# A change to a kernel

A Trainium2 kernel in Tile for eight cores. Each change is traced through the code before it is run; then its result is given, and at the end why.

## The inputs

From the reference program:

~~~python
D_MODEL = 1024
BATCH = 1
SEQ = 512
DEPTH = 2
D_MIX = D_MODEL
SB_HEAD_DIM = 64
SB_HEADS = (D_MIX // 2) // SB_HEAD_DIM
SB_WIDTH = SB_HEADS * SB_HEAD_DIM
SB_BLOCK = 128
GLA_HEADS = 4
GLA_DV = (D_MIX // 2) // GLA_HEADS
GLA_DK = GLA_DV // 2
GLA_K_WIDTH = GLA_HEADS * GLA_DK
GLA_V_WIDTH = GLA_HEADS * GLA_DV
GLA_RANK = 16
GLA_GATE_NORM = 16.0
GLA_CHUNK = 64
D_IN_PROJ = 3 * SB_WIDTH + 2 * GLA_K_WIDTH + 2 * GLA_V_WIDTH + GLA_RANK
N_GROUPS = 4
EXPERTS_PER_GROUP = 8
TOP_K_IN_GROUP = 2
D_EXPERT = 256
N_MOD = 6
EPS = 1e-6
kernel_name = "hybrid_sb_gla_hmoe_adaln"
_drawn_inputs = setup_float32
def setup_float32(seed: int = 0) -> dict:
    key = jax.random.key(0)
    ks = jax.random.split(key, 20)
    f32 = jnp.float32
    nrm = lambda k, shape, s: jax.random.normal(k, shape, f32) * s
    L, D = DEPTH, D_MODEL
    return {
        "x": nrm(ks[0], (BATCH, SEQ, D), 1.0),
        "c": nrm(ks[1], (BATCH, D), 1.0),
        "w_ada": nrm(ks[2], (L, D, N_MOD * D), 0.5 * D ** -0.5),
        "b_ada": nrm(ks[3], (L, N_MOD * D), 0.02),
        "norm_mix": 1.0 + nrm(ks[4], (L, D), 0.02),
        "norm_ffn": 1.0 + nrm(ks[5], (L, D), 0.02),
        "w_in": nrm(ks[6], (L, D, D_IN_PROJ), D ** -0.5),
        "w_gk2": nrm(ks[7], (L, GLA_RANK, GLA_K_WIDTH), GLA_RANK ** -0.5),
        "b_gk": 2.0 + nrm(ks[8], (L, GLA_K_WIDTH), 0.1),
        "q_gain": 1.0 + nrm(ks[9], (L, SB_HEAD_DIM), 0.02),
        "k_gain": 1.0 + nrm(ks[10], (L, SB_HEAD_DIM), 0.02),
        "gla_gain": 1.0 + nrm(ks[11], (L, GLA_DV), 0.02),
        "w_out": nrm(ks[12], (L, D_MIX, D), D_MIX ** -0.5),
        "w_router_grp": nrm(ks[13], (L, D, N_GROUPS), D ** -0.5),
        "b_router_grp": nrm(ks[14], (L, N_GROUPS), 0.01),
        "w_router_exp": nrm(ks[15], (L, D, N_GROUPS * EXPERTS_PER_GROUP), D ** -0.5),
        "b_router_exp": nrm(ks[16], (L, N_GROUPS * EXPERTS_PER_GROUP), 0.01),
        "w_gate": nrm(ks[17], (L, N_GROUPS, EXPERTS_PER_GROUP, D, D_EXPERT), D ** -0.5),
        "w_up": nrm(ks[18], (L, N_GROUPS, EXPERTS_PER_GROUP, D, D_EXPERT), D ** -0.5),
        "w_down": nrm(ks[19], (L, N_GROUPS, EXPERTS_PER_GROUP, D_EXPERT, D), D_EXPERT ** -0.5),
    }
def setup_float32(seed=0):
    import zlib
    import numpy as np
    out = dict(_drawn_inputs(seed))
    spreads = {}
    factors = {'norm_mix': 4.057,
     'norm_ffn': 3.149,
     'b_gk': 3.142,
     'q_gain': 8.0,
     'k_gain': 7.466,
     'gla_gain': 7.547,
     'b_router_grp': 5.635,
     'b_router_exp': 4.292}
    for name, (base, spread) in spreads.items():
        noise = np.random.default_rng([zlib.crc32(name.encode()), seed]).standard_normal(out[name].shape)
        drawn = base * np.exp(spread * noise) if base else spread * noise
        out[name] = __import__('jax').numpy.asarray(drawn.astype(out[name].dtype))
    for name, factor in factors.items():
        out[name] = (out[name] * factor).astype(out[name].dtype)
    return out
def setup_inputs():
    return {k: jnp.asarray(v).astype(jnp.bfloat16) for k, v in setup_float32(0).items()}
~~~

## The kernel

This version passes the check below. Parts that the changes do not touch are left out, as marked.

~~~python
import numpy as np
from concourse import mybir, bass
from concourse.kernels.custom_comms.mesh import (
    tile_mesh_allgather_device,
    tile_mesh_alltoall_device,
)
F32 = mybir.dt.float32
F16 = mybir.dt.float16
BF = mybir.dt.bfloat16
I32 = mybir.dt.int32
ACT = mybir.ActivationFunctionType
OP = mybir.AluOpType
AX = mybir.AxisListType
GROUPS = [list(range(8))]
# ... lines 15 to 27 left out
def _tables():
    i = np.arange(128)
    a, b = i[:, None], i[None, :]
    same = (a // 64) == (b // 64)
    parts = {
        "ident": (a == b) * 1.0,
# ... lines 34 to 51 left out
def kernel(tc, ins, outs):
    nc = tc.nc
    ve, te, gp, sy = nc.vector, nc.tensor, nc.gpsimd, nc.sync
# ... lines 55 to 58 left out
    ) as pp, tc.manual_schedule(
        engines={mybir.EngineType.PE, mybir.EngineType.Activation, mybir.EngineType.DVE}
    ):
        def ps(dt=F32):
            n = 512 if dt == F32 else 1024
            return pp.tile([128, n], dt, name="ps", tag="ps")
        def after(later, earlier, sync=True):
            cls = mybir.DependencyClass.Sync if sync else mybir.DependencyClass.NoSync
            tc.add_manual_dep(
                later.ins, earlier.ins.name, mybir.DependencyInfo(cls, mybir.DependencyReason.DATA), reason="gate"
            )
        sc = nc.scalar
        act_set = sc.preload_act_table_set
        def warm(n, dep=None):
            p = ps()
            for i in range(n):
# ... lines 75 to 90 stand in the diff
        pv = ve.partition_id()
        act_set("natural_log_exp_and_others")
        wz = pool.tile([128, 512], F16, name="wz")
        ve.memset(wz[:], 0.0)
        cb = pool.tile([128, 1], BF, name="cb")
        sy.dma_start(out=cb[:], in_=ins["c"][0].rearrange("(p o) -> p o", o=1))
        wa = [pool.tile([128, 6144], BF, name=f"wa{l}", tag=f"tW{l}") for l in range(2)]
        sy.dma_start(out=wa[0][:, 0:2048], in_=ins["w_ada"][0][:, 0:2048])
        tab = pool.tile([128, tab_np.shape[1]], F16, name="tab")
        sy.dma_start(out=tab[:, 0:128], in_=table[:, 0:128])
        T = {k: tab[:, o : o + n] for k, (o, n) in off.items()}
        xb = pool.tile([128, 4, 1024], BF, name="xb", tag="tC")
        xr = ins["x"][0].rearrange("(t p) d -> p t d", p=128)
        for t in range(4):
            sy.dma_start(out=xb[:, t], in_=xr[:, t])
        vecs = pool.tile([128, 128], BF, name="vecs")
# ... lines 107 to 118 left out
        gqk = [pool.tile([128, 2, 64], BF, name=f"gqk{l}") for l in range(2)]
        small = [pool.tile([128, 68], BF, name=f"small{l}") for l in range(2)]
        wrf = [pool.tile([128, 8, 36], BF, name=f"wrf{l}") for l in range(2)]
        brr = [pool.tile([1, 36], BF, name=f"brr{l}") for l in range(2)]
        def load_win(l):
            wi[l] = pool.tile([128, 8, 528], BF, name=f"wi{l}", tag="wi")
# ... lines 125 to 138 left out
            for k0 in (0, 4):
                for o, s, n in cols:
                    kk = slice(k0, k0 + 4)
# ... lines 142 to 163 left out
        def load_wout(l):
            wo[l] = pool.tile([128, 8, 128], BF, name=f"wo{l}", tag="wo")
# ... lines 166 to 170 left out
        def load_exp(l, gate=None):
            wgu[l] = pool.tile([128, 4, 8, 512], BF, name=f"wgu{l}", tag="wgu")
            wd[l] = pool.tile([128, 4, 2, 1024], BF, name=f"wd{l}", tag="wd")
# ... lines 174 to 188 left out
        gp.tensor_copy(idf[:], T["ident"])
        idb = pool.tile([128, 128], BF, name="idb")
        gp.tensor_copy(idb[:], T["ident"])
        tricf = pool.tile([128, 258], F32, name="tricf")
        gp.tensor_copy(tricf[:, 0:128], T["tric"])
        gp.tensor_copy(tricf[:, 128:256], T["suffc"])
        gp.tensor_copy(tricf[:, 256:258], T["chunk"])
# ... lines 196 to 199 left out
        def rsqrt(out, in_, n, tmp):
            ve.tensor_scalar(tmp, in_, 1.0 / n, EPS, op0=OP.mult, op1=OP.add)
# ... lines 202 to 206 left out
        ve.tensor_scalar(csg[:, 0:1], csg[:, 0:1], 1.0, None, op0=OP.add)
# ... lines 208 to 214 left out
        def gemv(name, jobs, dsts):
            n = len(jobs)
            p = ps()
            for i, (l, j) in enumerate(jobs):
# ... lines 219 to 223 left out
            def send():
                ve.tensor_reduce(
                    mp[:], p[:, 0 : 2 * n].rearrange("p (n t) -> p n t", t=2), axis=AX.X, op=OP.add
                )
                tile_mesh_allgather_device(tc, mg[:], mp[:], "R p f -> S p R f", replica_groups=GROUPS)
            def finish():
                ms = pool.tile([128, n], F32, name=f"ms{name}")
                got = ve.tensor_reduce(ms[:], mg[:].rearrange("p r f -> p f r"), axis=AX.X, op=OP.add)
                o = 0
                for l, j0, j1 in dsts:
                    w = j1 - j0
                    ve.tensor_tensor(mods[:, l, j0:j1], ms[:, o : o + w], vT2[:, l, j0:j1], op=OP.add)
                    o += w
                return got
            return send, finish
        sendA, finA = gemv("A", [(0, j) for j in range(16)], [(0, 0, 16)])
        sendA()
        pvv = ps(BF)
        te.transpose(pvv[:, 0:128], vecs[:], idb[:])
        ve.tensor_copy(vT[:], pvv[:, 0:128])
        xTb = pool.tile([128, 8, 512], BF, name="xTb", tag="wd")
# ... lines 245 to 248 left out
        for t in range(4):
            p = ps(BF)
            for k in range(8):
                te.transpose(p[:, k * 128 : (k + 1) * 128], xb[:, t, k * 128 : (k + 1) * 128], idb[:])
            pxs.append(p)
        for ts in ((0, 1), (2, 3)):
            for t in ts:
                if t < 2:
                    sqj = wk.tile([128, 1024], BF, name="sqj", tag="f2k", bufs=2)
                    sc.activation(sqj[:], xb[:, t], ACT.Square, accum_out=ss0[:, t : t + 1])
            for t in ts:
                (ve.tensor_copy if t % 2 == 0 else sc.copy)(
# ... lines 261 to 266 left out
        def fullgain(dst, l, sc_chunk, nrm):
            ve.scalar_tensor_tensor(
# ... lines 269 to 272 left out
                op0=OP.add,
# ... lines 274 to 276 left out
        after(sy.dma_start(out=wa[0][:, 2048:6144], in_=ins["w_ada"][0][:, 2048:6144]), gotA)
# ... lines 278 to 295 left out
        def shift_copy(sr):
            s16 = wk.tile([2, 2, 528], F16, name="sr")
            cp = ve.tensor_copy if not srn else sc.copy
# ... lines 299 to 302 left out
            sr0s.append(s16)
            srn.append(1)
        def shift_bcast():
            s16 = sr0s.pop()
            pb_, pc = ps(), ps()
            for i in range(2):
                te.matmul(pb_[:], ones16[0:2, :], s16[:, i, 0:512], start=i == 0, stop=i == 1)
            for i in range(2):
                te.matmul(pc[:, 0:16], ones16[0:2, :], s16[:, i, 512:528], start=i == 0, stop=i == 1)
            sc.copy(shw[:, 0:512], pb_[:])
            sc.copy(shw[:, 512:528], pc[:, 0:16])
# ... lines 314 to 319 left out
        for l in range(2):
            g_ = pool.tile([128, 64], F32, name=f"ggb{l}")
            ggb.append(g_)
# ... lines 323 to 332 left out
        def evac1(t, pb, plr, rs):
            ve.scalar_tensor_tensor(
                p1[:, t, 0:512], pb[t][:], rs[:, t : t + 1], shw[:, 0:512], op0=OP.mult, op1=OP.add
# ... lines 336 to 338 left out
            for h in range(2):
                sc.activation(
                    sqk[:],
                    p1[:, t, h * 64 : h * 64 + 64],
                    ACT.Square,
# ... lines 344 to 348 left out
        def evac_lr(plr, rs):
            for t in range(4):
                ve.scalar_tensor_tensor(
                    lrf[:, t],
                    plr[:, t * 16 : t * 16 + 16],
                    rs[:, t : t + 1],
                    shw[:, 512:528],
                    op0=OP.mult,
                    op1=OP.add,
# ... lines 358 to 361 left out
        hhi = pool.tile([128, 8, 512], F16, name="hhi", tag="tA")
# ... lines 363 to 368 left out
        xT = pool.tile([128, 512], F32, name="xT")
        ve.tensor_copy(xT[:].unsqueeze(1), xTb[:, bass.ds(pv, 1), :])
        for t in (2, 3):
            sqj = wk.tile([128, 1024], BF, name="sqj", tag="f2k", bufs=2)
            sc.activation(sqj[:], xb[:, t], ACT.Square, accum_out=ss0[:, t : t + 1])
# ... lines 374 to 376 left out
        def proj0(k, t):
            for i, h in enumerate((hhi, hlo)):
# ... lines 379 to 393 left out
        shift_bcast()
# ... lines 395 to 402 left out
        own = pool.tile([128, 2, 6], F32, name="own")
        ownG = pool.tile([128, 2, 2], F32, name="ownG")
        cst = pool.tile([128, 2, 36], F32, name="cst")
        wrof = pool.tile([128, 2, 36], BF, name="wrof")
        idb1 = pool.tile([128, 1], BF, name="idb1")
        gp.memset(idb1[:], 1.0)
        sf2 = pool.tile([128, 2, 8, 2], F16, name="sf2")
        def router_const(l):
# ... lines 411 to 421 left out
            sc.copy(cst[:, l], p[:, 0:36])
        def mods_send():
            send, finB[0] = gemv(
# ... lines 425 to 428 left out
            return send
        def mods_finish():
            finB[0]()
            fullgain(Gm, 1, 1, 48)
            for l in range(2):
                fullgain(Gf, l, 4, 56)
            for l in range(2):
                ve.tensor_copy(
                    own[:, l, :].unsqueeze(2),
                    mods[:, l].rearrange("p (c d) -> p c d", c=6)[:, :, bass.ds(pv, 1)],
                )
                ve.tensor_copy(ownG[:, l, 0:1], Gm[:, l, bass.ds(pv, 1)])
                ve.tensor_copy(ownG[:, l, 1:2], Gf[:, l, bass.ds(pv, 1)])
            for l in range(2):
                ve.tensor_copy(wrof[:, l], wrf[l][:, bass.ds(pv, 1), :].rearrange("p a b -> p (a b)"))
                ve.tensor_copy(sf2[:, l, :, 0], mods[:, l, 24:32])
                ve.tensor_tensor(sf2[:, l, :, 1], mods[:, l, 24:32], sf2[:, l, :, 0], op=OP.subtract)
            load_win(1)
# ... lines 447 to 452 stand in the diff
                    ve.tensor_scalar(iot[:], iot[:], float(CAP), None, op0=OP.add)
                    with tc.For_i(0, 4, 1) as e:
                        oh = wk.tile([128, 4, CAP], F16, name="ohx", tag="az", bufs=3)
                        ve.tensor_tensor(
                            oh[:],
                            iot[:].unsqueeze(1).to_broadcast([128, 4, CAP]),
                            posm[:]
                            .rearrange("p (t e) -> p t e", t=4)[:, :, bass.ds(e, 1)]
                            .to_broadcast([128, 4, CAP]),
                            op=OP.is_equal,
                        )
                        pw = wk.tile([128, 4, CAP], F16, name="pwx", tag="az", bufs=3)
                        ve.tensor_tensor(
                            pw[:], oh[:], cmb[:, :, bass.ds(e, 1)].to_broadcast([128, 4, CAP]), op=OP.mult
                        )
                        ve.tensor_tensor(
                            oh[:], oh[:], rs[:].unsqueeze(2).to_broadcast([128, 4, CAP]), op=OP.mult
# ... lines 470 to 476 stand in the diff
                                    oh[:, t],
                                    rT[:, 4 * n : 4 * n + 4, t * 128 : (t + 1) * 128],
                                    start=t == 0,
# ... lines 480 to 486 stand in the diff
                            )
                        xg = wk.tile([128, 8, CAP], F16, name="xgx", tag="az", bufs=3)
                        ve.tensor_tensor(
                            xg[:],
                            p[:, 0:512].rearrange("p (k s) -> p k s", k=8),
# ... lines 492 to 498 stand in the diff
                                xg[:, k],
                                wgu[l][:, bass.ds(e, 1), k].rearrange("p a n -> p (a n)"),
                                start=k == 0,
                                stop=k == 7,
                            )
                        si = wk.tile([64, 256], F32, name="six", tag="si", bufs=2)
# ... lines 505 to 511 stand in the diff
                            )
                        aT = wk.tile([128, 2, 64], F16, name="aTx", tag="aT", bufs=2)
# ... lines 514 to 520 stand in the diff
                                    aT[:, f],
                                    wd[l][:, bass.ds(e, 1), f, n * 512 : (n + 1) * 512].rearrange(
                                        "p a n -> p (a n)"
                                    ),
                                    start=f == 0,
# ... lines 526 to 538 stand in the diff
                                pst[:, h * 256 : h * 256 + 256],
                                start=True,
                                stop=True,
                            )
                            ve.tensor_tensor(ysend[:, h, k], ysend[:, h, k], p[:, 0:256], op=OP.add)
        for l in range(2):
            DT = F32 if l == 0 else F16
            idn = idf[:] if l == 0 else T["ident"]
            if l == 1:
                ly[0] = 1
                rs1 = pool.tile([128, 4], F32, name="rs1")
                ss = pool.tile([128, 4], F32, name="ss1")
                got = ve.tensor_reduce(ss[:], ssg[:].rearrange("p r f -> p f r"), axis=AX.X, op=OP.add)
                rsqrt(rs1[:], ss[:], 1024.0, ss[:])
                gains(1, got)
                load_exp(1, got)
# ... lines 555 to 557 left out
                for t in range(4):
                    for k in range(8):
                        lh = rA[:, t // 2, k, (t % 2) * 128 : (t % 2) * 128 + 128]
# ... lines 561 to 573 left out
            if l == 0:
                ngains = []
                for i in range(2):
                    ng_ = pool.tile([128, 1], F32, name=f"ngain{i}")
                    ngains.append(ng_)
# ... lines 579 to 591 left out
            for t in range(4):
                te.transpose(pl[0:64, t * 128 : (t + 1) * 128], lr2[:, t], T["ident"])
            lrT = wk.tile([64, 512], F16, name="lrT")
            sc.copy(lrT[:], pl[0:64, 0:512])
# ... lines 596 to 599 left out
            if l == 0:
# ... lines 601 to 603 left out
                sc.copy(K2[:, :, 0:64], kn)
                ve.tensor_tensor(qn, p1[:, :, 0:64], rkv[:, :, 0:1].to_broadcast([128, 4, 64]), op=OP.mult)
                sc.copy(Q2[:, :, 0:64], qn)
# ... lines 607 to 634 left out
            if l == 0:
                for t in range(4):
                    te.transpose(pk[:, t * 128 : (t + 1) * 128], K2[:, t], T["ident"])
                for t in range(4):
                    te.transpose(pq[:, t * 128 : (t + 1) * 128], Q2[:, t, 0:128], T["ident"])
                for t in range(4):
                    te.transpose(pq[0:64, 512 + t * 128 : 512 + (t + 1) * 128], Q2[:, t, 128:192], T["ident"])
# ... lines 642 to 645 left out
                sc.copy(qT[0:64, 512:1024], pq[0:64, 512:1024])
            else:
                for t in range(4):
                    te.transpose(pk[0:64, t * 128 : (t + 1) * 128], qkn[:, t, 64:128], T["ident"])
                for t in range(4):
                    te.transpose(pq[0:64, t * 128 : (t + 1) * 128], qkn[:, t, 0:64], T["ident"])
# ... lines 652 to 656 left out
            tA_, tB_, tC_ = (
                (tricf[:, 0:128], tricf[:, 128:256], tricf[:, 256:258])
                if l == 0
                else (T["tric"], T["suffc"], T["chunk"])
# ... lines 661 to 663 left out
            def score(i):
                n, parts = banks[i]
                z = ps()
                for kb, o in parts:
                    zr = z[:, o : o + 512 - kb * 128]
                    kc = slice(kb * 128, (kb + 1) * 128)
# ... lines 670 to 674 left out
                zs.append(z)
            azs = []
            def clamp(i):
# ... lines 678 to 680 left out
                azs.append(az)
# ... lines 682 to 687 left out
            def spmax_a(i):
                n = banks[i][0]
                sp = pool.tile([128, 512], F16, name=f"sp{i}_{l}", tag=f"sp{i}")
                ve.scalar_tensor_tensor(sp[:, 0:n], zs[i][:, 0:n], 1.0, azs[i][:, 0:n], op0=OP.mult, op1=OP.max)
                spt[i] = sp
            def spmax_b(i):
# ... lines 694 to 696 left out
                ve.tensor_tensor(
                    dg, dg, T["mdiag"].unsqueeze(1).to_broadcast([128, len(parts), 128]), op=OP.mult
# ... lines 699 to 702 left out
            def suffix(i, mid=None):
                n, parts = banks[i]
                s = ps()
                for kb, o in parts:
                    te.matmul(s[:, o : o + 512 - kb * 128], T["negtri"], sps[kb], start=True, stop=kb == 3)
                    for k2 in range(kb + 1, 4):
                        te.matmul(
                            s[:, o + (k2 - kb) * 128 : o + 512 - kb * 128],
                            T["negone"],
                            sps[k2],
                            start=False,
                            stop=k2 == 3,
                        )
                w = pool.tile([128, 512], F16, name=f"w{i}_{l}", tag=f"w{i}")
# ... lines 717 to 720 left out
                ve.tensor_tensor(
                    dg, dg, T["mincl"].unsqueeze(1).to_broadcast([128, len(parts), 128]), op=OP.mult
# ... lines 723 to 745 left out
            kw = wk.tile([128, 256], DT, name=f"kw{l}", tag="kw")
# ... lines 747 to 751 left out
            gp.tensor_tensor(v3(kw[:]), p1[:, :, 320:384], v3(e13[:, 256:512]), op=OP.mult)
# ... lines 753 to 773 left out
            sc.copy(qdT[:], pqd[0:64, :])
# ... lines 775 to 782 left out
            for n in range(7):
                t, o = n // 2, (n % 2) * 64
                te.matmul(
                    pkv[n % 2][0:64, t * 128 : (t + 1) * 128],
                    kw[o : o + 64, t * 64 : (t + 1) * 64],
# ... lines 788 to 808 left out
            for t in range(4):
                ops_ = [(T["diff"], v(t)) for v in vts]
                if t:
                    ops_ += [(T["carry"], v(t - 1)) for v in vts]
                for n, (a_, b_) in enumerate(ops_):
# ... lines 814 to 820 left out
            for n in range(1, 8):
                m = n - 1
                kvp = pkv[m % 2][0:64, (m // 2) * 128 : (m // 2 + 1) * 128]
                st = pool.tile([64, 128], DT, name=f"st{n}_{l}", tag=f"st{n}")
                if n == 1:
                    ve.tensor_copy(st[:], kvp)
                else:
                    ve.scalar_tensor_tensor(
                        st[:], sts[m][:], dec[:, m : m + 1], kvp, op0=OP.mult, op1=OP.add
                    )
                sts.append(st)
# ... lines 832 to 839 left out
                if n == 2:
                    ve.tensor_tensor(
                        scT[:],
                        psc[:].rearrange("p (t n) -> p t n", t=4),
                        T["mgla"].unsqueeze(1).to_broadcast([128, 4, 128]),
# ... lines 845 to 847 left out
            sc.copy(du[:, 0].rearrange("p t d -> p (t d)"), pdu[:, 0:256])
# ... lines 849 to 857 left out
                )
            suffix(1)
            for n in range(1, 8):
                t, cch = n // 2, n % 2
                te.matmul(
                    pobs[t // 2][cch * 64 : cch * 64 + 64, (t % 2) * 128 : (t % 2 + 1) * 128],
                    qdm[:, n * 64 : (n + 1) * 64],
                    sts[n][:],
                    start=False,
                    stop=n in (2, 3, 6, 7),
                )
            if l == 0:
                mp()
                ve.tensor_tensor(
                    du[:, 1].rearrange("p t d -> p (t d)"),
                    pdu[:, 0:256],
# ... lines 874 to 879 stand in the diff
            for t in range(4):
                sc.activation(
                    ob2[:],
                    pobs[t // 2][:, (t % 2) * 128 : (t % 2 + 1) * 128],
                    ACT.Square,
                    accum_out=so[:, t : t + 1],
                )
            rsqrt(ro[:], so[:], 128.0, so[:])
            def obps(t):
                ve.scalar_tensor_tensor(
                    ob_[:, t, 64:128],
                    pobs[t // 2][:, (t % 2) * 128 : (t % 2) * 128 + 64],
                    ro[:, t : t + 1],
                    U[:, 1, t * 64 : t * 64 + 64],
                    op0=OP.mult,
# ... lines 895 to 900 left out
            for t in range(4):
                for n, v in enumerate(vts):
                    te.matmul(
                        po[0:64, t * 128 : (t + 1) * 128],
                        v(t),
                        T["ident"],
# ... lines 907 to 928 left out
            sc.copy(chi[0:64, :], po[0:64, :])
            if l == 0:
                sc.activation(chi[64:128, :], pot[64:128, 0:512], ACT.Copy, scale=ngain[64:128, :])
            else:
                ve.tensor_scalar(chi[64:128, :], pot[64:128, 0:512], ngain[64:128, :], None, op0=OP.mult)
            srcs = [chi]
            if l == 0:
                clo = pool.tile([128, 512], F16, name="clo")
                ve.tensor_tensor(clo[0:64, :], po[0:64, :], chi[0:64, :], op=OP.subtract)
                ve.scalar_tensor_tensor(
                    clo[64:128, :],
                    pot[64:128, :],
                    ngain[64:128, :],
                    chi[64:128, :],
                    op0=OP.mult,
# ... lines 944 to 960 stand in the diff
            alo = wk.tile([128, 512], F16, name="alo")
            x2 = wk.tile([128, 512], BF, name="x2b")
            a16 = wk.tile([128, 512], F16, name="a16")
            sts_ = wk.tile([128, 2, 74], F32, name="sts_")
            at16 = wk.tile([128, 512], F16, name="at16")
            pat = ps(F16)
            pys = [ps(), ps()]
            def outproj(h, i):
                for k in range(8):
                    te.matmul(
                        pys[h][:, 0:256],
                        wo[l][:, k],
                        rc[i][:, h, k],
                        start=i == 0 and k == 0,
                        stop=i == len(rc) - 1 and k == 7,
                    )
            def update(h):
                hs = slice(h * 256, h * 256 + 256)
                ve.scalar_tensor_tensor(
                    xT[:, hs], pys[h][:, 0:256], own[:, l, 2:3], xT[:, hs], op0=OP.mult, op1=OP.add
                )
                ve.tensor_scalar(a16[:, hs], xT[:, hs], ownG[:, l, 1:2], None, op0=OP.mult)
                sc.activation(x2[:, hs], xT[:, hs], ACT.Square)
                ve.scalar_tensor_tensor(
                    alo[:, hs], xT[:, hs], ownG[:, l, 1:2], a16[:, hs], op0=OP.mult, op1=OP.subtract
                )
            def stat(h):
                pst = ps()
                for j in range(2):
                    sl = slice((2 * h + j) * 128, (2 * h + j + 1) * 128)
                    te.matmul(pst[:, j * 37 + 36 : j * 37 + 37], x2[:, sl], idb1[:], start=True, stop=True)
# ... lines 992 to 997 stand in the diff
            outproj(1, 0)
            stat(0)
            if len(rc) > 1:
                outproj(1, 1)
            update(1)
            for t in (0, 1):
                te.transpose(pat[:, t * 128 : (t + 1) * 128], a16[:, t * 128 : (t + 1) * 128], T["ident"])
            stat(1)
# ... lines 1006 to 1014 stand in the diff
            lgt = wk.tile([128, 4, 37], F32, name="lgt")
            for h in range(2):
                red = ve.tensor_reduce(
                    lgt[:, 2 * h : 2 * h + 2].rearrange("p t f -> p (t f)"),
                    stg[:, h].rearrange("p r f -> p f r"),
                    axis=AX.X,
                    op=OP.add,
                )
            rs = wk.tile([128, 4], F32, name="rs")
            rst = wk.tile([128, 4], F32, name="rst")
            rsqrt(rs[:], lgt[:, :, 36], 1024.0, rst[:])
            warm(7, red)
            lo = wk.tile([128, 4, 36], F32, name="lo")
            ve.tensor_tensor(
                lo[:], lgt[:, :, 0:36], rs[:].unsqueeze(2).to_broadcast([128, 4, 36]), op=OP.mult
            )
            ve.tensor_tensor(lo[:], lo[:], cst[:, l].unsqueeze(1).to_broadcast([128, 4, 36]), op=OP.add)
# ... lines 1032 to 1037 left out
            ve.scalar_tensor_tensor(
# ... lines 1039 to 1043 left out
                op1=OP.add,
# ... lines 1045 to 1055 left out
            te.matmul(
                ppos[:, 0:16], T["pretri"], mk16[:].rearrange("p t e -> p (t e)"), start=True, stop=False
# ... lines 1058 to 1067 left out
            posm = wk.tile([128, 16], F16, name="posm")
            ve.scalar_tensor_tensor(
                posm[:],
# ... lines 1071 to 1074 left out
                op1=OP.add,
# ... lines 1076 to 1078 left out
            def oh_scale(t):
                ve.tensor_scalar(ohs[t], ohs[t], rs[:, t : t + 1], None, op0=OP.mult)
            for t in range(4):
                ve.tensor_tensor(
                    ohs[t],
                    T["iota"].unsqueeze(1).to_broadcast([128, 4, CAP]),
                    posm[:, 4 * t : 4 * t + 4].unsqueeze(2).to_broadcast([128, 4, CAP]),
# ... lines 1086 to 1091 left out
            cmb = wk.tile([128, 4, 4], F32, name="cmb")
            ve.tensor_tensor(
                cmb[:], emo[:], m8[:, :, 0].unsqueeze(2).to_broadcast([128, 4, 4]), op=OP.subtract
# ... lines 1095 to 1102 left out
            sc.activation(cmb[:], cmb[:], ACT.Exp)
            gs = wk.tile([128, 4], F32, name="gs")
            ve.tensor_reduce(gs[:], ge[:], axis=AX.X, op=OP.add)
            ve.tensor_scalar(dm[:], dm[:], 1.0, None, op0=OP.add)
# ... lines 1107 to 1109 left out
            ve.tensor_tensor(cmb[:], cmb[:], cw[:].unsqueeze(2).to_broadcast([128, 4, 4]), op=OP.mult)
            ve.reciprocal(rst[:], rs[:])
            cmr = wk.tile([128, 4, 4], F32, name="cmr")
            ve.tensor_tensor(cmr[:], cmb[:], rst[:].unsqueeze(2).to_broadcast([128, 4, 4]), op=OP.mult)
# ... lines 1114 to 1116 left out
            pgs = [ps() for _ in range(4)]
            for t in range(4):
                for k in range(8):
                    te.matmul(
                        pgs[k // 2][:, (k % 2) * 256 : (k % 2) * 256 + 256],
                        rT[:, k, t * 128 : (t + 1) * 128],
# ... lines 1123 to 1126 left out
            for k in range(8):
                p = pgs[k // 2][:, (k % 2) * 256 : (k % 2) * 256 + 256]
                if k in (0, 1, 4, 5):
                    ve.tensor_scalar(xg[:, k], p, mods[:, l, 24 + k : 25 + k], None, op0=OP.add)
# ... lines 1131 to 1146 left out
            act_set("silu_and_others")
            ycs = []
            acts16 = []
            def gate_up(pr, k0, k1, p):
                for k in range(k0, k1):
                    for h in range(2):
                        e = 2 * pr + h
# ... lines 1154 to 1166 left out
            def act_t(act):
                pt = ps(F16)
                for f in range(2):
                    te.transpose(pt[:, f * 128 : (f + 1) * 128], act[:, f * 128 : (f + 1) * 128], T["ident"])
# ... lines 1171 to 1173 left out
            def down(pr, aT):
                yc = wk.tile([128, 1024], F16, name="yc", bufs=2)
                for n in range(2):
                    p = ps()
                    for f in range(2):
                        for h in range(2):
                            te.matmul(
                                p[h * 64 : h * 64 + 64, :],
                                aT[:, f, h * 64 : (h + 1) * 64],
                                wd[l][:, 2 * pr + h, f, n * 512 : (n + 1) * 512],
# ... lines 1184 to 1186 left out
                    (sc.copy if n == 0 else ve.tensor_copy)(yc[:, n * 512 : (n + 1) * 512], p[:])
                ycs.append(yc)
            pga, pgb = ps(), ps()
            gate_up(0, 0, 8, pga)
            cnt = nc.values_load(
# ... lines 1192 to 1197 left out
            PS = []
            for p2 in range(2):
                p = ps(F16)
                for t in range(4):
                    te.transpose(
                        p[:, t * 128 : (t + 1) * 128],
                        PW[:, 4 * t + 2 * p2 : 4 * t + 2 * p2 + 2].rearrange("p e s -> p (e s)"),
                        T["ident"],
                    )
                s_ = pool.tile([128, 512], F16, name=f"PS{p2}")
                sc.copy(s_[:], p[:, 0:512])
                PS.append(s_)
            aT0 = act_t(act0)
            gate_up(1, 4, 8, pgb)
            act1 = swiglu(pgb)
            down(0, aT0)
            aT1 = act_t(act1)
# ... lines 1215 to 1314 stand in the diff
                        out=outs[0][0, h * 256 : h * 256 + 256].rearrange("(t p) d -> p t d", p=128),
                        in_=ro_[:, 2 * h : 2 * h + 2].rearrange("p t r d -> p t (r d)"),
                    )
                    if h == 0:
                        after(st_, last)
~~~

## The check

Each version is built for the chip and then run in the instruction-level simulator with its race detector on. The run must end, and the outputs must be finite and agree with the reference within bounds. A version can fail by a data race, a semaphore race, a deadlock, NaN or inf, wrong values, a read of memory that it has not written, or a refusal by the build. The simulator fills memory that was never written with NaN and refuses most reads of bytes that still belong to an earlier tile. Tile gives a tile its slot at its first write; tiles of one tag take their slots in the order in which the code first writes them, while other ready work may be reordered; a deadlock over slots is found when the kernel is built. The race detector takes semaphore waits and drains, with what follows from them, as order. Queue order serves between TensorE's matmuls and transposes, except in the row-tile case below; on another engine it does not order a compute instruction's write after an earlier compute instruction's read, whatever the distance. It also counts as data races, when nothing orders them, two engines on one PSUM bank and 32-partition quadrant, reads included; two matmuls from different row tiles of one tiling mode into one bank and quadrant; and two Pool instructions in which different Q7 cores both read or both write the same 16 partitions, the cores being counted from each operand's start partition. A wait on an engine's compute instruction covers its earlier compute instructions. Most reads of SBUF or PSUM bytes last written under another tensor's name are refused, padding included.

## Change 1, to the kernel above

~~~diff
--- before.py
+++ after.py
@@ -75,16 +75,18 @@
                 m = te.matmul(p[:], wz[:, 0:128], wz[:], start=True, stop=True)
                 if i == 0 and dep is not None:
                     after(m, dep)
-        def exchange(pairs):
-            with tc.collective(
-                replica_groups=GROUPS, shared_outs=[o for o, _, _ in pairs], sems=len(pairs)
-            ) as cc:
-                inc = [
-                    cc.remote_dma_broadcast_einops(o, i, remote_sem=cc.sems[n], **kw)
-                    for n, (o, i, kw) in enumerate(pairs)
-                ]
-                for n, (o, i, kw) in enumerate(pairs):
-                    cc.wait_inc(cc.sems[n], inc[n], acquire=[o])
+        class Exchange:
+            def __init__(self, outs_):
+                self.cm = tc.collective(replica_groups=GROUPS, shared_outs=outs_, sems=len(outs_))
+                self.cc = self.cm.__enter__()
+                self.n = 0
+            def send(self, o, i, kw):
+                cc, n = self.cc, self.n
+                self.n += 1
+                inc = cc.remote_dma_broadcast_einops(o, i, remote_sem=cc.sems[n], **kw)
+                cc.wait_inc(cc.sems[n], inc, acquire=[o])
+            def close(self):
+                self.cm.__exit__(None, None, None)
         AG = dict(repeat="R p f -> S p R f")
         A2A = dict(rearrange="R p S f -> S p R f")
         pid = sy.partition_id()
@@ -447,6 +449,8 @@
             load_small(1)
         def overflow(l, h, cnt, posm, cmb, rs, rT, ysend):
             with tc.If(cnt > CAP, preferred_fallthrough_block=False):
+                pab = [ps(), ps()]
+                pt_ = ps(F16)
                 iot = wk.tile([128, CAP], F16, name="iot")
                 ve.tensor_copy(iot[:], T["iota"])
                 with tc.For_i(1, 512 // CAP, 1):
@@ -470,7 +474,7 @@
                         )
                         xs = wk.tile([64, 1024], F16, name="xs", tag="qdT")
                         for n in range(2):
-                            p = ps()
+                            p = pab[n]
                             for t in range(4):
                                 te.matmul(
                                     p[0:64, :],
@@ -480,7 +484,7 @@
                                     stop=t == 3,
                                 )
                             sc.copy(xs[:, n * 512 : (n + 1) * 512], p[0:64, :])
-                        p = ps(F16)
+                        p = pt_
                         for k in range(8):
                             te.transpose(
                                 p[:, k * 64 : (k + 1) * 64], xs[:, k * 128 : (k + 1) * 128], T["ident"][0:64, 0:64]
@@ -492,7 +496,7 @@
                             mods[:, l, 24:32].unsqueeze(2).to_broadcast([128, 8, CAP]),
                             op=OP.add,
                         )
-                        p = ps()
+                        p = pab[0]
                         for k in range(8):
                             te.matmul(
                                 p[0:64, :],
@@ -505,7 +509,7 @@
                         sc.activation(si[:], p[0:64, 0:256], ACT.Silu)
                         act = wk.tile([64, 256], F16, name="actx", tag="act", bufs=2)
                         ve.tensor_tensor(act[:], si[:], p[0:64, 256:512], op=OP.mult)
-                        p = ps(F16)
+                        p = pt_
                         for f in range(2):
                             te.transpose(
                                 p[:, f * 64 : (f + 1) * 64], act[:, f * 128 : (f + 1) * 128], T["ident"][0:64, 0:64]
@@ -514,7 +518,7 @@
                         ve.tensor_copy(aT[:].rearrange("p f s -> p (f s)"), p[:, 0:128])
                         yc = wk.tile([64, 1024], F16, name="ycx", tag="kiT")
                         for n in range(2):
-                            p = ps()
+                            p = pab[n]
                             for f in range(2):
                                 te.matmul(
                                     p[0:64, :],
@@ -526,13 +530,13 @@
                                     stop=f == 1,
                                 )
                             sc.copy(yc[:, n * 512 : (n + 1) * 512], p[0:64, :])
-                        p = ps(F16)
+                        p = pt_
                         for t in range(4):
                             te.transpose(p[0:64, t * 128 : (t + 1) * 128], pw[:, t], T["ident"])
                         pst = wk.tile([64, 512], F16, name="pstx", tag="at16")
                         sc.copy(pst[:], p[0:64, 0:512])
                         for k in range(8):
-                            p = ps()
+                            p = pab[k % 2]
                             te.matmul(
                                 p[:, 0:256],
                                 yc[:, k * 128 : (k + 1) * 128],
@@ -874,6 +878,13 @@
                     du[:, 0].rearrange("p t d -> p (t d)"),
                     op=OP.subtract,
                 )
+            stg = pool.tile([128, 2, 8, 74], F32, name="stg", tag="tW1")
+            rT = pool.tile([128, 8, 512], F16, name="rT", tag="tC")
+            rc = [
+                pool.tile([128, 2, 8, 256], F16, name=f"rc{i}", tag="t" + "AB"[i])
+                for i in range(2 if l == 0 else 1)
+            ]
+            xc = Exchange([r_[:, h] for h in range(2) for r_ in rc] + [stg[:, h] for h in range(2)] + [rT[:]])
             ob2 = wk.tile([128, 128], F32, name="ob2")
             so = wk.tile([128, 4], F32, name="so")
             ro = wk.tile([128, 4], F32, name="ro")
@@ -944,17 +955,9 @@
                     op1=OP.subtract,
                 )
                 srcs.append(clo)
-            rc = [
-                pool.tile([128, 2, 8, 256], F16, name=f"rc{i}", tag="t" + "AB"[i])
-                for i in range(len(srcs))
-            ]
-            exchange(
-                [
-                    (rc[i][:, h], srcs[i][:, h * 256 : h * 256 + 256], AG)
-                    for h in range(2)
-                    for i in range(len(srcs))
-                ]
-            )
+            for h in range(2):
+                for i in range(len(srcs)):
+                    xc.send(rc[i][:, h], srcs[i][:, h * 256 : h * 256 + 256], AG)
             if l == 0:
                 mods_finish()
             warm(16 if l == 0 else 10)
@@ -992,6 +995,7 @@
                     te.matmul(pst[:, j * 37 : j * 37 + 36], a16[:, sl], wrof[:, l], start=True, stop=False)
                     te.matmul(pst[:, j * 37 : j * 37 + 36], alo[:, sl], wrof[:, l], start=False, stop=True)
                 ve.tensor_copy(sts_[:, h], pst[:, 0:74])
+                xc.send(stg[:, h], sts_[:, h], AG)
             for i in range(len(rc)):
                 outproj(0, i)
             update(0)
@@ -1006,9 +1010,8 @@
             for t in (2, 3):
                 te.transpose(pat[:, t * 128 : (t + 1) * 128], a16[:, t * 128 : (t + 1) * 128], T["ident"])
             sc.copy(at16[:], pat[:, 0:512])
-            stg = pool.tile([128, 2, 8, 74], F32, name="stg", tag="tA")
-            rT = pool.tile([128, 8, 512], F16, name="rT", tag="tC")
-            exchange([(stg[:, h], sts_[:, h], AG) for h in range(2)] + [(rT[:], at16[:], AG)])
+            xc.send(rT[:], at16[:], AG)
+            xc.close()
             router_const(l)
             if l == 0:
                 srp = shift_rows(1)
@@ -1215,100 +1218,88 @@
             down(1, aT1)
             yrecv = pool.tile([128, 2, 8, 256], F16, name="yrecv", tag="tW1")
             ysend = pool.tile([128, 2, 8, 256], F16, name="ysend", tag="tW0")
-            with tc.collective(replica_groups=GROUPS, shared_outs=[yrecv[:, h] for h in range(2)], sems=2) as cc:
-                inc = []
-                for h in range(2):
-                    for k2 in range(4):
-                        p = ps()
-                        for k in (2 * k2, 2 * k2 + 1):
-                            for pr in range(2):
-                                te.matmul(
-                                    p[:, (k % 2) * 256 : (k % 2) * 256 + 256],
-                                    ycs[pr][:, k * 128 : (k + 1) * 128],
-                                    PS[pr][:, h * 256 : h * 256 + 256],
-                                    start=pr == 0,
-                                    stop=pr == 1,
-                                )
-                        (sc.copy if k2 % 2 else ve.tensor_copy)(
-                            ysend[:, h, 2 * k2 : 2 * k2 + 2].rearrange("p k n -> p (k n)"), p[:]
-                        )
-                    overflow(l, h, cnt, posm, cmb, rs, rT, ysend)
-                    if h == 1:
-                        cc.wait_inc(cc.sems[0], inc[0], acquire=[yrecv[:, 0]])
-                    inc.append(
-                        cc.remote_dma_broadcast_einops(yrecv[:, h], ysend[:, h], remote_sem=cc.sems[h], **A2A)
-                    )
-                    if h == 1:
-                        cc.wait_inc(cc.sems[1], inc[1], acquire=[yrecv[:, 1]])
-            if l == 0:
-                act_set("natural_log_exp_and_others")
+            if l == 0:
                 rA = pool.tile([128, 2, 8, 256], F16, name="rA", tag="tB")
                 a16m = pool.tile([128, 512], F16, name="a16m")
                 ssg = pool.tile([128, 8, 4], F32, name="ssg")
                 ssp = pool.tile([128, 4], F32, name="ssp")
                 x2 = wk.tile([128, 512], BF, name="x2b")
-                pss = ps()
                 outs_ = [rA[:, 0], rA[:, 1], ssg[:]]
             else:
                 xo16 = pool.tile([128, 512], BF, name="xo16", tag="a16m")
-                pf = [ps(BF), ps(BF)]
                 xf = pool.tile([128, 4, 128], BF, name="xf")
-                ro_ = pool.tile([128, 4, 8, 128], BF, name="ro_", tag="tC")
+                ro_ = pool.tile([128, 4, 8, 128], BF, name="ro_", tag="tA")
                 outs_ = [ro_[:, 2 * h : 2 * h + 2] for h in range(2)]
-            with tc.collective(replica_groups=GROUPS, shared_outs=outs_, sems=len(outs_)) as cc:
-                inc = []
-                for h in range(2):
-                    hs = slice(h * 256, h * 256 + 256)
-                    p = ps()
-                    for k in range(8):
-                        te.matmul(p[:, 0:256], T["ident"], yrecv[:, h, k], start=k == 0, stop=k == 7)
-                    ve.scalar_tensor_tensor(
-                        (xT if l == 0 else xo16)[:, hs],
-                        p[:, 0:256],
-                        own[:, l, 5:6],
-                        xT[:, hs],
-                        op0=OP.mult,
-                        op1=OP.add,
+            xc = Exchange([yrecv[:, h] for h in range(2)] + outs_)
+            def scatter(h, k2):
+                p = ps()
+                for k in (2 * k2, 2 * k2 + 1):
+                    for pr in range(2):
+                        te.matmul(
+                            p[:, (k % 2) * 256 : (k % 2) * 256 + 256],
+                            ycs[pr][:, k * 128 : (k + 1) * 128],
+                            PS[pr][:, h * 256 : h * 256 + 256],
+                            start=pr == 0,
+                            stop=pr == 1,
+                        )
+                return p
+            def scatter_copy(h, k2, p):
+                (sc.copy if k2 % 2 else ve.tensor_copy)(
+                    ysend[:, h, 2 * k2 : 2 * k2 + 2].rearrange("p k n -> p (k n)"), p[:]
+                )
+            def ysum(h):
+                p = ps()
+                for k in range(8):
+                    te.matmul(p[:, 0:256], T["ident"], yrecv[:, h, k], start=k == 0, stop=k == 7)
+                return p
+            for k2 in range(4):
+                scatter_copy(0, k2, scatter(0, k2))
+            early = [scatter(1, 0), scatter(1, 1)]
+            overflow(l, 0, cnt, posm, cmb, rs, rT, ysend)
+            xc.send(yrecv[:, 0], ysend[:, 0], A2A)
+            for k2 in range(4):
+                scatter_copy(1, k2, early[k2] if k2 < 2 else scatter(1, k2))
+            overflow(l, 1, cnt, posm, cmb, rs, rT, ysend)
+            xc.send(yrecv[:, 1], ysend[:, 1], A2A)
+            if l == 0:
+                act_set("natural_log_exp_and_others")
+            for h in range(2):
+                hs = slice(h * 256, h * 256 + 256)
+                p = ysum(h)
+                ve.scalar_tensor_tensor(
+                    (xT if l == 0 else xo16)[:, hs],
+                    p[:, 0:256],
+                    own[:, l, 5:6],
+                    xT[:, hs],
+                    op0=OP.mult,
+                    op1=OP.add,
+                )
+                if l == 0:
+                    if h == 0:
+                        shift_bcast()
+                    ve.tensor_scalar(a16m[:, hs], xT[:, hs], ownG[:, 1, 0:1], None, op0=OP.mult)
+                    sc.activation(x2[:, hs], xT[:, hs], ACT.Square)
+                    xc.send(rA[:, h], a16m[:, hs], AG)
+                else:
+                    pf = ps(BF)
+                    for j in range(2):
+                        t = 2 * h + j
+                        te.transpose(pf[:, j * 128 : j * 128 + 128], xo16[:, t * 128 : (t + 1) * 128], idb[:])
+                    last = sc.copy(xf[:, 2 * h : 2 * h + 2].rearrange("p t d -> p (t d)"), pf[:, 0:256])
+                    xc.send(
+                        ro_[:, 2 * h : 2 * h + 2],
+                        xf[:, 2 * h : 2 * h + 2],
+                        dict(repeat="R p t d -> S p t R d"),
                     )
-                    if l == 0:
-                        if h == 0:
-                            shift_bcast()
-                        ve.tensor_scalar(a16m[:, hs], xT[:, hs], ownG[:, 1, 0:1], None, op0=OP.mult)
-                        sc.activation(x2[:, hs], xT[:, hs], ACT.Square)
-                        inc.append(
-                            cc.remote_dma_broadcast_einops(rA[:, h], a16m[:, hs], remote_sem=cc.sems[h], **AG)
-                        )
-                    else:
-                        for t in (2 * h, 2 * h + 1):
-                            te.transpose(
-                                pf[h][:, (t % 2) * 128 : (t % 2) * 128 + 128],
-                                xo16[:, t * 128 : (t + 1) * 128],
-                                idb[:],
-                            )
-                        last = sc.copy(
-                            xf[:, 2 * h : 2 * h + 2].rearrange("p t d -> p (t d)"), pf[h][:, 0:256]
-                        )
-                        inc.append(
-                            cc.remote_dma_broadcast_einops(
-                                ro_[:, 2 * h : 2 * h + 2],
-                                xf[:, 2 * h : 2 * h + 2],
-                                remote_sem=cc.sems[h],
-                                repeat="R p t d -> S p t R d",
-                            )
-                        )
-                if l == 0:
-                    for t in range(4):
-                        te.matmul(
-                            pss[:, t : t + 1],
-                            x2[:, t * 128 : (t + 1) * 128],
-                            idb1[:],
-                            start=True,
-                            stop=True,
-                        )
-                    ve.tensor_copy(ssp[:], pss[:, 0:4])
-                    inc.append(cc.remote_dma_broadcast_einops(ssg[:], ssp[:], remote_sem=cc.sems[2], **AG))
-                for n, o in enumerate(outs_):
-                    cc.wait_inc(cc.sems[n], inc[n], acquire=[o])
+            if l == 0:
+                pss = ps()
+                for t in range(4):
+                    te.matmul(
+                        pss[:, t : t + 1], x2[:, t * 128 : (t + 1) * 128], idb1[:], start=True, stop=True
+                    )
+                ve.tensor_copy(ssp[:], pss[:, 0:4])
+                xc.send(ssg[:], ssp[:], AG)
+            xc.close()
             if l == 1:
                 for h in range(2):
                     st_ = sy.dma_start(
~~~

### Trace

1. Hunks in order.
   - `exchange` becomes class `Exchange`: one collective stays open, and each `send` is followed at once by its own `wait_inc`.
   - `overflow`: three PSUM tiles (`pab[0]`, `pab[1]`, `pt_`) replace the per-use `ps()`.
   - `stg` (now tag tW1), `rT` (tC) and `rc` (tA, tB) are made before `ob2`, and the collective opens there.
   - The `rc` exchange becomes sends in h, i order.
   - `stat(h)` sends `stg[:, h]`.
   - `rT` is sent and the collective is closed.
   - The tail: one collective covers `yrecv` and the final outputs, `early` scatters are added, and `ro_` moves from tC to tA.

2. Semaphore numbering. Layer 0 opens with `rc0[0], rc1[0], rc0[1], rc1[1], stg0, stg1, rT`, so 7 semaphores. The sends run h=0: i=0,1 (n=0,1); h=1: i=0,1 (n=2,3); stat(0) n=4; stat(1) n=5; rT n=6. Layer 1 has `rc0[0], rc0[1], stg0, stg1, rT`, 5 semaphores for n=0..4. In the tail, layer 0 has yrecv0, yrecv1, rA0, rA1, ssg (n=0..4), and layer 1 has yrecv0, yrecv1 and two `ro_` halves (n=0..3). Every wait has its own semaphore and its own `inc`, and every semaphore is used once. No wait can be met by another transfer's increment.

3. Can send-then-wait make a cycle across cores? Every core waits for n only after sending n, and the send of n needs local work and receipts below n. On the PE queue `outproj(1, 0)` stands before `stat(0)`, so stg0 also needs n=2; its send follows that one. rT needs `update(1)`, again lower numbers. By induction on n all cores advance. The cost is lost overlap only.

4. Does an `If` between sends break this? `xc.send(yrecv[:, 0], ...)` waits before overflow(1). A core that takes the branch in overflow(0) sends late, and the others wait. No branch contains a send, so each core reaches both. The old body also had `overflow` inside an open collective, with the send of half 0 in flight across the second `If`; now that wait precedes it.

5. Nested collectives? `tile_mesh_allgather_device` is called in `send` of gemv. `mods_finish` calls `finB[0]()`, a reduce of `mg` and adds, then `fullgain`, DVE copies and a subtract, plus loads. The call `mp()` under `if l == 0` stands before the new opening; `mods_send` returns `send`, and the assignment of `mp` at that call is in left-out lines. `router_const` and `shift_rows` follow `xc.close()`. No nested collective is printed.

6. Tag tW1: wa[1], stg(0), yrecv(0), stg(1), yrecv(1). Does early opening put stg over live w_ada weights? gemv B's matmuls run when `gemv` is called, before its `send` can exist, so if `mp` is that `send` they precede the opening. stg(0) is read into `lgt` before yrecv(0) is named. yrecv(0) is read by `ysum` before layer 1 makes stg(1). Size: stg is 2·8·74·4 = 4736 B, wa is 12288 B.

7. Tag tA: hhi, rc0(0), rc0(1), ro_. hhi is read by the projection, long before `du`. rc0(1) is read last by `outproj(1, 0)`, before the router and so before the tail collective. ro_ is 4·8·128·2 = 8192 B, the same as hhi. The old tag tC would have made ro_, an output of the now-joint collective, wait for rT's slot until `overflow` has read rT; tA avoids that.

8. Tag tC: xb, rT(0), rT(1). xb is read by transposes and squares at the start. rT(0)'s last readers are `pgs` and overflow in layer 0, before layer 1's opening. Tag tB: among others rc1(0), and later rA; rc1 is finished by `outproj(1, 1)`, and rA is read by layer 1's projection. Layer 1's rc has only one tile, so `"AB"[i]` leaves tB alone, and rA is not overwritten. `len(rc)` is 2 and 1, as `len(srcs)` is.

9. New readers and writers. `ssg`, `a16m`, `ssp` are written before use: a16m by `ve.tensor_scalar`, ssp from pss, ssg by the last send, whose wait acquires it before layer 1 reduces it. `x2` is made in the tail at l=0 and written by both Square halves before the `pss` matmuls. `last` is set in the loop.

10. PSUM slots. A [128, 512] F32 or [128, 1024] BF/F16 tile is one 2 KiB bank, and there are 8 banks; the pool's `bufs` line is left out. `early` holds two tiles across overflow(0), and `pab` and `pt_` add three: five. The passing code already holds `pgs` (four) together. For h=0 each scatter's tile frees after its copy. After overflow(0), scatter(1, 2) follows the copies of early 0 and 1. No tile waits on one that its own consumer precedes.

11. Are the early tiles ordered across the branch? PE writes them before the `If`; ACT or DVE copies them after. They are distinct banks from pab and pt_, so neither overwriting nor a shared bank arises. The copies are ordinary tracked reads.

12. Reuse in overflow. xs n=0,1 use pab[0], pab[1]; `sc.copy` reads each. Gate/up overwrites pab[0] with start=True at k=0; Silu on ACT and then the multiply on DVE read it. Those are same-bank accesses by two engines, and the Trainium skill's PSUM page makes that a collision, which Tile serializes within a tensor. yc uses both again; the last loop takes pab[k % 2]: k=0 bank 0, k=2 must wait for DVE's add of k=0, a tracked write after read. pt_ takes three transposes, each read before the next.

13. Stale has_written bits? Each group in pab begins with start=True, which by that page clears the bank over the written quadrants. The gate write covers partitions 0-63; the final matmul covers 0-127 with start=True. Reads stay inside what was written: 0:64 after 64-row outputs, `[:, 0:256]` after a 128-row output.

14. Tiles named outside the loop but first written inside it: the slot would be taken in the nested loop body. Both accesses and the barrier at each back edge lie there, so nothing printed contradicts a consistent slot; how the builder frees it is not shown.

15. Weighing: numbering, tag order, cross-core order and PSUM counts all close. The riskiest new access is stg on tW1 and rT on tC opened to peers earlier; program-order last readers of wa[1], xb and rT(0) close it. Remaining doubt lies in the loop-held PSUM tiles and the long-open collective. The forecast is a pass.

Verdict before the run: it passes the check (chance of passing: 73 in 100).

### Result

The version passed the check.

## Why change 1 passed

A near version deadlocked:

~~~text
concourse.bass_interp.DeadlockException: Deadlock detected!
Tile ps_1421 (needed by I-1387, BassTileConditionalBlock from kernel.py::451) is waiting for a slot of tag 'ps' (without tag= or offset=, a tile's tag is its name) of pool 'ps' (bufs=8); only 2 of that tag's slots are held (by ps_1377, ps_1382), but this control-flow block can't start until as many are free as its body uses.
If the tiles on a line above must be live at the same time, raise bufs= for their tag or give some of them another tag.
Core 0, ins I-1502, InstRemoteDMABroadcastHostgenTriggerAnt from kernel.py::86 deadlocked waiting for instruction I-1483, InstTensorTensor from kernel.py::545 to complete in instruction I-1502
[cut]
~~~

From that version to this one (the hunks that bear on the fault; one other is left out):

~~~diff
--- before.py
+++ after.py
@@ -450,4 +450,6 @@
         def overflow(l, h, cnt, posm, cmb, rs, rT, ysend):
             with tc.If(cnt > CAP, preferred_fallthrough_block=False):
+                pab = [ps(), ps()]
+                pt_ = ps(F16)
                 iot = wk.tile([128, CAP], F16, name="iot")
                 ve.tensor_copy(iot[:], T["iota"])
@@ -473,5 +475,5 @@
                         xs = wk.tile([64, 1024], F16, name="xs", tag="qdT")
                         for n in range(2):
-                            p = ps()
+                            p = pab[n]
                             for t in range(4):
                                 te.matmul(
@@ -483,5 +485,5 @@
                                 )
                             sc.copy(xs[:, n * 512 : (n + 1) * 512], p[0:64, :])
-                        p = ps(F16)
+                        p = pt_
                         for k in range(8):
                             te.transpose(
@@ -495,5 +497,5 @@
                             op=OP.add,
                         )
-                        p = ps()
+                        p = pab[0]
                         for k in range(8):
                             te.matmul(
@@ -508,5 +510,5 @@
                         act = wk.tile([64, 256], F16, name="actx", tag="act", bufs=2)
                         ve.tensor_tensor(act[:], si[:], p[0:64, 256:512], op=OP.mult)
-                        p = ps(F16)
+                        p = pt_
                         for f in range(2):
                             te.transpose(
@@ -517,5 +519,5 @@
                         yc = wk.tile([64, 1024], F16, name="ycx", tag="kiT")
                         for n in range(2):
-                            p = ps()
+                            p = pab[n]
                             for f in range(2):
                                 te.matmul(
@@ -529,5 +531,5 @@
                                 )
                             sc.copy(yc[:, n * 512 : (n + 1) * 512], p[0:64, :])
-                        p = ps(F16)
+                        p = pt_
                         for t in range(4):
                             te.transpose(p[0:64, t * 128 : (t + 1) * 128], pw[:, t], T["ident"])
~~~

The easiest place to break is `overflow(l, 0, ...)`, called while `early = [scatter(1, 0), scatter(1, 1)]` holds two PSUM tiles. Their copies, `scatter_copy(1, k2, early[k2] ...)`, stand after both that call and `xc.send(yrecv[:, 0], ysend[:, 0], A2A)`.

The deciding rule comes from the message: a control-flow block "can't start until as many are free as its body uses". This version's body names three `ps` tiles: `pab = [ps(), ps()]` and `pt_ = ps(F16)`. Two held and three needed make five of `bufs=8`.

The near version's body called `ps()` or `ps(F16)` at each use: 2+1+1+1+2+1+8 = 16 per expert pass. The message prints no demand. With two of eight slots held, six were free, so the block wanted more than six. The starting kernel makes the same 16 calls in this body and passed with `bufs=8`, so the block wanted no more than eight. The holders `ps_1377` and `ps_1382` are likely the two early tiles. The block waits for slots that only the later copies release. I-1502, the send, waits for I-1483, the `ysend` add in the block.

Reusing three tiles stays sound: within each tile every new group starts after tracked reads of the previous one, and begins with `start=True` or is a transpose.

On a chip. No chip run of this version is shown, and a pass in the simulator leaves that open.

The trace in hindsight. The forecast was right. Step 10 decided it with the five-slot sum, but on two gaps: `bufs` was left out (the message prints 8), and the rule that a block needs all its body's slots free at its start was missing. Its order argument, "No tile waits on one that its own consumer precedes", names no such rule.

Step 3, "Every core waits for n only after sending n" and "The cost is lost overlap only", is false. `cc.wait_inc` by default executes nothing; later accesses to the `acquire=` buffers wait. The induction itself stands, with the reads of those buffers in place of the waits.

Step 4, "waits before overflow(1)" and "now that wait precedes it", is false for the same reason: `ysum` waits, the start of `overflow(1)` does not.

Step 14 guessed where the slots are taken; the pass settles that this build accepts it. The long-open collective is also settled for the check.

To carry over. When tiles that the block does not itself use are held across a Tile `If`, add them to the slots of the same tag that the block's whole body uses (never more than `bufs`, however many tiles it names), and compare the sum with `bufs`; code order inside the block does not reduce that demand.
